# A change to a kernel

A Trainium2 kernel in Tile for eight cores. Each change is traced through the code before it is run; then its result is given, and at the end why.

## The inputs

From the reference program:

~~~python
D_MODEL = 2048
BATCH = 1
SEQ = 256
DEPTH = 1
CHUNK = 64
CONV_WIDTH = 1024
CONV_K = 3
HG_HEADS = 8
HG_DK = 128
HG_DV = 128
HG_WIDTH = HG_HEADS * HG_DK
HG_CHUNK = 16
ATT_HEADS = 8
ATT_DH = 128
ATT_WIDTH = ATT_HEADS * ATT_DH
ATT_LEFT_CHUNKS = 8
BAND = ATT_LEFT_CHUNKS + 1
MAX_REL_DIST = 256
D_FF = 4 * D_MODEL
PLE_DIM = 256
N_BRANCH = 3
EPS = 1e-6
LB_FLOOR = 1e-30
MASK_VALUE = -1e30
IN_COLS = 3 * CONV_WIDTH + 4 * HG_WIDTH + 3 * ATT_WIDTH + N_BRANCH * D_MODEL
kernel_name = "hybrid_gated_conv_hgrn2_chunkattn_encoder"
_drawn_inputs = setup_float32
def setup_float32(seed: int = 0) -> dict:
    key = jax.random.key(0)
    ks = jax.random.split(key, 20)
    f32 = jnp.float32
    def nrm(k, shape, scale):
        return jax.random.normal(k, shape, f32) * scale
    return {
        "x": nrm(ks[0], (BATCH, SEQ, D_MODEL), 1.0),
        "p": nrm(ks[1], (DEPTH, BATCH, SEQ, PLE_DIM), 1.0),
        "w_in": nrm(ks[2], (DEPTH, D_MODEL, IN_COLS), D_MODEL ** -0.5),
        "conv_w": nrm(ks[3], (DEPTH, CONV_K, CONV_WIDTH), CONV_K ** -0.5),
        "hg_lb_logits": nrm(ks[4], (DEPTH, HG_WIDTH), 0.5),
        "hg_norm_g": 1.0 + nrm(ks[5], (DEPTH, HG_DV), 0.02),
        "att_rel_bias": nrm(ks[6], (DEPTH, ATT_HEADS, 2 * MAX_REL_DIST + 1), 0.2),
        "w_branch": nrm(ks[7], (DEPTH, N_BRANCH, CONV_WIDTH, D_MODEL), CONV_WIDTH ** -0.5),
        "w_o": nrm(ks[8], (DEPTH, D_MODEL, D_MODEL), D_MODEL ** -0.5),
        "w_ff1": nrm(ks[9], (DEPTH, D_MODEL, D_FF), D_MODEL ** -0.5),
        "w_ff2": nrm(ks[10], (DEPTH, D_FF, D_MODEL), D_FF ** -0.5),
        "w_ple_in": nrm(ks[11], (DEPTH, PLE_DIM, D_MODEL), PLE_DIM ** -0.5),
        "w_ple_gate": nrm(ks[12], (DEPTH, D_MODEL, D_MODEL), D_MODEL ** -0.5),
        "g_mix": 1.0 + nrm(ks[13], (DEPTH, D_MODEL), 0.02),
        "g_ff": 1.0 + nrm(ks[14], (DEPTH, D_MODEL), 0.02),
        "g_ple": 1.0 + nrm(ks[15], (DEPTH, D_MODEL), 0.02),
        "g_final": 1.0 + nrm(ks[16], (D_MODEL,), 0.02),
    }
def setup_float32(seed=0):
    import zlib
    import numpy as np
    out = dict(_drawn_inputs(seed))
    spreads = {}
    factors = {'hg_norm_g': 8.0, 'att_rel_bias': 4.234, 'g_ff': 3.489, 'g_ple': 8.0, 'g_final': 2.904}
    for name, (base, spread) in spreads.items():
        noise = np.random.default_rng([zlib.crc32(name.encode()), seed]).standard_normal(out[name].shape)
        drawn = base * np.exp(spread * noise) if base else spread * noise
        out[name] = __import__('jax').numpy.asarray(drawn.astype(out[name].dtype))
    for name, factor in factors.items():
        out[name] = (out[name] * factor).astype(out[name].dtype)
    return out
def setup_inputs():
    return {k: jnp.asarray(v).astype(jnp.bfloat16) for k, v in setup_float32(0).items()}
~~~

## The kernel

This version passes the check below.

~~~python
import ml_dtypes
import numpy as np
from concourse import bass, mybir
F32 = mybir.dt.float32
BF = mybir.dt.bfloat16
AF = mybir.ActivationFunctionType
OP = mybir.AluOpType
AX = mybir.AxisListType.X
GROUPS = [list(range(8))]
EPS = 1e-6
LOG_FLOOR = float(np.log(np.float32(1e-30)))
LN_SET = "natural_log_exp_and_others"
TANH_SET = "exp_and_others"
def input_shard_spec():
    c = ("core_a", "core_b", "hbm")
    return {
        "w_branch": (None, None, None, c),
        "w_o": (None, None, c),
        "w_ff1": (None, None, c),
        "w_ff2": (None, c, None),
        "w_ple_in": (None, None, c),
        "w_ple_gate": (None, None, c),
        "conv_w": (None, None, c),
        "att_rel_bias": (None, c, None),
        "g_ff": (None, c),
        "g_ple": (None, c),
        "g_final": (c,),
    }
def _consts():
    s = np.arange(128)[:, None]
    t = np.arange(128)[None, :]
    level = np.where(t > s, np.floor(np.log2(np.maximum(s ^ t, 1))), -1.0)
    level = np.where(s == t, 7.0, level)
    blocks = [(s == t), level, (s + t == 127)]
    return np.concatenate([x.astype(ml_dtypes.bfloat16) for x in blocks], axis=1)
def kernel(tc, ins, outs):
    nc = tc.nc
    out = outs[0]
    PE, V, S, P = nc.tensor, nc.vector, nc.scalar, nc.gpsimd
    w_in = ins["w_in"]
    ET = mybir.EngineType
    SPE, ACT, PEE, POOL, DVE = ET.SP, ET.Activation, ET.PE, ET.Pool, ET.DVE
    with (
        tc.sbuf_pool(name="keep", bufs=1) as kp,
        tc.sbuf_pool(name="wts", bufs=16) as wp,
        tc.sbuf_pool(name="tmp", bufs=2) as tp,
        tc.psum_pool(name="pmm", bufs=5) as pm,
        tc.psum_pool(name="paux", bufs=3) as pa,
    ):
        def keep(shape, dt, name, tag=None):
            return kp.tile(shape, dt, name=name, tag=tag or name)
        def mm_tile(shape, dt=F32):
            return pm.tile(shape, dt, name="mm", tag="mm")
        def aux_tile(shape, dt=F32):
            return pa.tile(shape, dt, name="aux", tag="aux")
        stream = []
        depth = [8.0]
        def sync_dep(a, b):
            tc.add_manual_dep(
                a.ins, b.ins.name, mybir.DependencyInfo(mybir.DependencyClass.Sync, mybir.DependencyReason.DATA),
                reason="order",
            )
        def wload(dst, src, after=None, cost=1.56):
            d = nc.sync.dma_start(out=dst, in_=src)
            if after is not None:
                sync_dep(d, after)
            queued = cost
            for e, c in reversed(stream):
                queued += c
                if queued > depth[0]:
                    sync_dep(d, e)
                    break
            stream.append((d, cost))
        def wtile(c):
            w = wp.tile([128, 2048], BF, name="w", tag="w")
            return w[:].rearrange("p (k c) -> p k c", c=c)
        def load_cols(src, after=None, c=256, parts=1):
            v = wtile(c)
            s3 = src.rearrange("(k p) c -> p k c", p=128)
            n = 2048 // c // parts
            for i in range(parts):
                wload(v[:, i * n:(i + 1) * n], s3[:, i * n:(i + 1) * n], after[i] if isinstance(after, list) else after, 1.56 / parts)
            return v
        yga = [keep([128, 8, 256], BF, f"yga{i}") for i in range(3)]
        rcv = keep([128, 8, 256], BF, "rcv")
        mga = [keep([128, 8, 256], BF, f"mga{t}") for t in range(2)]
        hga = [keep([128, 8, 256], BF, f"hga{t}") for t in range(2)]
        pga = yga[:2]
        h2ga = hga
        h3a = mga
        ssa = [keep([128, 8], F32, f"ssa{t}") for t in range(2)]
        ss2a = [keep([128, 8], F32, f"ss2a{t}") for t in range(2)]
        ss3a = [keep([128, 16], F32, f"ss3a{t}") for t in range(2)]
        shared1 = [x[:] for x in yga + [rcv] + mga + hga + ssa + ss2a + ss3a]
        cst_d = nc.inline_tensor(_consts(), name="consts")
        xt = keep([128, 2, 2048], BF, "xt", "rA")
        ident = keep([128, 128], BF, "ident")
        vecs = keep([24, 128], BF, "vecs")
        ones = keep([128, 128], BF, "ones")
        V.memset(ones[:], 1.0)
        eps = keep([128, 1], F32, "eps")
        V.memset(eps[:], EPS)
        nfl = keep([128, 1], F32, "nfl")
        V.memset(nfl[:], -LOG_FLOOR)
        one1 = keep([128, 1], F32, "one1")
        V.memset(one1[:], 1.0)
        ones_f = keep([128, 256], F32, "ones_f")
        V.memset(ones_f[:], 1.0)
        u = keep([128, 258], F32, "u")
        V.memset(u[:, 0:2], 0.0)
        cst = keep([128, 2, 128], BF, "cst")
        level, anti = cst[:, 0], cst[:, 1]
        mask = keep([128, 8, 128], BF, "mask")
        BT = keep([128, 256], BF, "BT")
        gfin = keep([128, 256], BF, "gfin")
        wpi = keep([128, 2, 256], BF, "wpi")
        pt_in = keep([128, 2, 256], BF, "pt_in")
        xo = keep([128, 2, 256], BF, "xo")
        W = {}
        with (
            tc.manual_schedule(engines={SPE, ACT, PEE, POOL, DVE}),
            tc.collective(replica_groups=GROUPS, shared_outs=shared1, sems=29) as cc,
        ):
            sems = list(cc.sems)
            def bcast(dst, src, acq, **kw):
                sem = sems.pop()
                inc = cc.remote_dma_broadcast_einops(dst, src, remote_sem=sem, **kw)
                cc.wait_inc(sem, inc, acquire=[acq])
            def gather(dst, src):
                bcast(dst, src, dst, repeat="R p f -> S p R f")
            def gather1(dst, src):
                bcast(dst.rearrange("p (r f) -> p r f", r=8), src, dst, repeat="R p f -> S p R f")
            S.preload_act_table_set(LN_SET)
            x3 = ins["x"][0, :, :].rearrange("(t p) c -> p t c", p=128)
            wload(xt[:, :, 0:1024], x3[:, :, 0:1024])
            nc.sync.dma_start(out=ident[:], in_=cst_d[:, 0:128])
            nc.sync.dma_start(out=vecs[0:16, :], in_=ins["g_mix"][0, :].rearrange("(k p) -> k p", p=128))
            pid = nc.sync.partition_id()
            def load_head(n, g):
                v = wtile(128)
                wload(v, w_in[0, :, bass.ds(pid * 128 + g * 1024, 128)].rearrange("(k p) c -> p k c", p=128), cost=2.9)
                W[n] = v
            def load_gate(b, after=None, hks=(0, 1)):
                base = 10240 + 2048 * b
                W.setdefault(("gate", b), [])
                for hk in hks:
                    v = wtile(256)
                    wload(v, w_in[0, hk * 1024:(hk + 1) * 1024, bass.ds(pid * 256 + base, 256)].rearrange("(k p) c -> p k c", p=128), after)
                    W["gate", b].append(v)
            gcol = (pid + 1 + (pid + 5) // 8) * 1024
            def load_grp(p, j):
                W["grp", p, j] = load_cols(w_in[0, j * 512:(j + 1) * 512, bass.ds(gcol + p * 512, 512)], c=512)
            load_grp(0, 0)
            wload(xt[:, :, 1024:2048], x3[:, :, 1024:2048])
            load_grp(0, 1)
            load_grp(0, 2)
            load_head("hf", 4)
            nc.sync.dma_start(out=cst[:], in_=cst_d[:, 128:384].rearrange("p (b t) -> p b t", b=2))
            for lo, src in ((16, ins["g_ff"][0, :]), (18, ins["g_ple"][0, :])):
                nc.sync.dma_start(out=vecs[lo:lo + 2, :], in_=src.rearrange("(k p) -> k p", p=128))
            nc.sync.dma_start(out=vecs[20:23, :], in_=ins["conv_w"][0, :, :])
            nc.sync.dma_start(out=vecs[23:24, :], in_=ins["hg_norm_g"][0, :].rearrange("(o p) -> o p", o=1))
            load_grp(0, 3)
            for j in range(4):
                load_grp(1, j)
            load_gate(2)
            rb_ap = ins["att_rel_bias"][0, 0, :]
            nc.sync.dma_start(out=BT[:], in_=bass.AP(tensor=rb_ap.tensor, offset=rb_ap.offset + 129, ap=[[1, 128], [1, 256]]))
            load_head("cb", 0)
            load_gate(1, None, (0,))
            warm = aux_tile([128, 128])
            for _ in range(30):
                PE.matmul(warm[:], ones[:], ones[:], start=True, stop=True)
            pv = aux_tile([128, 16], BF)
            PE.transpose(pv[:], vecs[0:16, :], ident[0:16, 0:16])
            gmf = keep([128, 16], F32, "gmf")
            V.tensor_copy(gmf[:], pv[:])
            xT = keep([128, 16, 256], BF, "xT", "rX")
            xN = keep([128, 16, 256], BF, "xN", "rX2")
            pss0 = [mm_tile([128, 256]) for _ in range(4)]
            def grp(p, j, pss):
                x_ = xN if p else xT
                kd = [(k, d) for k in range(j * 4, j * 4 + 4) for d in range(4)]
                for k, d in sorted(kd, key=lambda e: e[1]) if j == 3 else kd:
                    PE.matmul(pss[d][:], W["grp", p, j][:, k % 4, d * 128:(d + 1) * 128], x_[:, k, :], start=k == 0, stop=k == 15)
            def transposed(q, t, split):
                pt = aux_tile([128, 4, 128], BF)
                for k in range(4):
                    c = q * 4 + k
                    PE.transpose(pt[:, k, :], xt[:, t, c * 128:(c + 1) * 128], ident[:])
                tt = slice(t * 128, (t + 1) * 128)
                if split:
                    V.tensor_tensor(xT[:, q * 4:q * 4 + split, tt], pt[:, 0:split], gmf[:, q * 4:q * 4 + split].unsqueeze(2).to_broadcast([128, split, 128]), OP.mult)
                for k in range(split, 4):
                    S.activation(xT[:, q * 4 + k, tt], pt[:, k, :], AF.Copy, scale=gmf[:, q * 4 + k:q * 4 + k + 1])
            for q, t, split in ((0, 0, 4), (0, 1, 1), (1, 0, 4), (1, 1, 2)):
                transposed(q, t, split)
            grp(0, 0, pss0)
            for q, t, split in ((2, 0, 4), (2, 1, 1), (3, 0, 4), (3, 1, 2)):
                transposed(q, t, split)
            jj = keep([128, 2048], BF, "junk", "rB")
            dgs = []
            NA = 1024
            for t in range(2):
                ss = tp.tile([128, 2], F32, name="ss")
                V.scalar_tensor_tensor(out=jj[:, NA:], in0=xt[:, t, NA:], scalar=1.0, in1=xt[:, t, NA:], op0=OP.mult, op1=OP.mult, accum_out=ss[:, 1:2])
                V.tensor_scalar(out=ss[:, 1:2], in0=ss[:, 1:2], scalar1=1.0 / 2048, scalar2=EPS, op0=OP.mult, op1=OP.add)
                S.activation(jj[:, 0:NA], xt[:, t, 0:NA], AF.Square, accum_out=ss[:, 0:1])
                st = tp.tile([128, 1], F32, name="st")
                S.activation(st[:], ss[:, 0:1], AF.Ln, bias=ss[:, 1:2], scale=1.0 / 2048)
                r = tp.tile([128, 1], F32, name="r")
                S.activation(r[:], st[:], AF.Exp, scale=-0.5)
                dgs.append(r)
            for t in range(2):
                dg = keep([128, 128], F32, f"dgx{t}")
                V.tensor_scalar(out=dg[:], in0=ident[:], scalar1=dgs[t][:], scalar2=None, op0=OP.mult)
                dgs[t] = dg
            R = keep([128, 256], F32, "R")
            def proj_T(w):
                ps = mm_tile([128, 256])
                for k in range(16):
                    PE.matmul(ps[:], w[:, k, :], xN[:, k, :], start=k == 0, stop=k == 15)
                return ps
            gt = keep([128, 3, 2, 256], F32, "gt")
            def gate_mm(b, cb, ps=None, ks=range(16)):
                ps = ps or mm_tile([128, 256])
                for k in ks:
                    PE.matmul(ps[:], W["gate", b][k // 8][:, k % 8, cb * 128:(cb + 1) * 128], xN[:, k, :], start=k == 0, stop=k == 15)
                return ps
            vT = keep([128, 24], F32, "vT")
            gff, gple, cw = vT[:, 16:18], vT[:, 18:20], vT[:, 20:23]
            ngh = keep([128, 1], F32, "ngh")
            grp(0, 1, pss0)
            grp(0, 2, pss0)
            ps_zr, psR = aux_tile([128, 256]), aux_tile([128, 256])
            for k in range(16):
                if k == 6:
                    for t in range(2):
                        PE.matmul(psR[:, t * 128:(t + 1) * 128], ones_f[:, 0:128], dgs[t][:], start=True, stop=True)
                PE.matmul(ps_zr[:], W["hf"][:, k, :], xT[:, k, :], start=k == 0, stop=k == 15)
            V.tensor_copy(R[:], psR[:])
            for q in range(4):
                P.tensor_tensor(xN[:, q * 4:(q + 1) * 4], xT[:, q * 4:(q + 1) * 4], R[:].unsqueeze(1).to_broadcast([128, 4, 256]), OP.mult)
            ps_z = keep([128, 256], F32, "z")
            V.tensor_tensor(ps_z[:], ps_zr[:], R[:], OP.mult)
            pv2 = aux_tile([128, 24], BF)
            PE.transpose(pv2[:], vecs[:], ident[0:24, 0:24])
            V.tensor_copy(vT[:], pv2[:])
            for l in range(8):
                V.tensor_scalar(out=mask[:, l], in0=level, scalar1=float(l), scalar2=None, op0=OP.is_equal)
            grp(0, 3, pss0)
            az = keep([128, 256], F32, "az")
            ls = keep([128, 256], F32, "ls")
            lk = keep([128, 256], F32, "lk")
            kb = keep([128, 256], BF, "kb")
            Gc = keep([128, 256], F32, "Gc")
            S.activation(az[:], ps_z[:], AF.Abs)
            S.activation(az[:], az[:], AF.Exp, scale=-1.0)
            S.activation(az[:], az[:], AF.Ln, bias=one1[:])
            V.scalar_tensor_tensor(out=ls[:], in0=ps_z[:], scalar=0.0, in1=az[:], op0=OP.min, op1=OP.subtract)
            S.activation(az[:], ls[:], AF.Abs, bias=nfl[:])
            S.activation(az[:], az[:], AF.Exp, scale=-1.0)
            S.activation(az[:], az[:], AF.Ln, bias=one1[:])
            V.tensor_tensor(lk[:], ls[:], ps_z[:], OP.subtract)
            V.scalar_tensor_tensor(out=az[:], in0=ls[:], scalar=LOG_FLOOR, in1=az[:], op0=OP.max, op1=OP.add)
            S.activation(kb[:], lk[:], AF.Exp)
            V.tensor_tensor_scan(Gc[:], ones_f[:], az[:], 0.0, OP.mult, OP.add)
            V.tensor_scalar(out=ngh[:], in0=vT[:, 23:24], scalar1=0.5, scalar2=None, op0=OP.mult)
            snd0 = keep([128, 8, 256], BF, "snd0", "rB")
            for d in range(4):
                V.tensor_tensor(snd0[:, d, :], pss0[d][:], R[:], OP.mult)
            D = keep([128, 8, 256], F32, "D", "rD")
            EX = keep([128, 2, 8, 256], BF, "EX", "rA")
            E, X = EX[:, 0], EX[:, 1]
            def half(a, b, side):
                return a.rearrange("p (n two b) -> p n two b", two=2, b=b)[:, :, side, :]
            for l in range(8):
                b = 1 << l
                edge = half(Gc[:], b, 0)[:, :, b - 1:b].to_broadcast([128, 128 // b, b])
                V.tensor_tensor(half(D[:, l, :], b, 0), edge, half(Gc[:], b, 0), OP.subtract)
                V.tensor_tensor(half(D[:, l, :], b, 1), half(Gc[:], b, 1), edge, OP.subtract)
            def x_side(side, m):
                for l in range(8):
                    b = 1 << l
                    V.tensor_tensor(half(X[:, l, :], b, side), half(E[:, l, :], b, side), half(m, b, side), OP.mult)
            pss1 = [mm_tile([128, 256])] + [aux_tile([128, 256]) for _ in range(3)]
            for j in range(4):
                grp(1, j, pss1)
            S.activation(E[:, 0:4], D[:, 0:4], AF.Exp)
            for d in range(4):
                if d % 2:
                    ev = V.tensor_copy(snd0[:, 4 + d, :], pss1[d][:])
                else:
                    S.copy(snd0[:, 4 + d, :], pss1[d][:])
            S.activation(E[:, 4:8], D[:, 4:8], AF.Exp)
            S.preload_act_table_set(TANH_SET)
            x_side(0, kb[:])
            mark = ev
            load_gate(1, mark, (1,))
            depth[0] = 3.95
            load_gate(0)
            for b in (2, 0, 1):
                W["br", b] = load_cols(ins["w_branch"][0, b, :, :])
            W["o"] = [load_cols(ins["w_o"][0, 0:1024, :])]
            bcast(rcv[:], snd0[:].rearrange("p r t -> p (r t)"), rcv[:], rearrange="R p (S f) -> S p R f")
            r_cc, r_ch, qb, r_hi, r_hg, r_aq, r_ak, r_av = [rcv[:, i, :] for i in range(8)]
            def do_gate(b, cb):
                ps = gate_mm(b, cb)
                S.activation(gt[:, b, cb, :], ps[:], AF.Tanh, scale=0.5)
            def gate_fin(b, cb):
                V.tensor_scalar(out=gt[:, b, cb], in0=gt[:, b, cb], scalar1=0.5, scalar2=0.5, op0=OP.mult, op1=OP.add)
            do_gate(2, 0)
            do_gate(2, 1)
            gate_fin(2, 0)
            V.memset(BT[0:64, 0:64], -1e30)
            qT = keep([128, 256], BF, "qT")
            V.tensor_scalar(out=qT[:], in0=r_aq, scalar1=128.0 ** -0.5, scalar2=None, op0=OP.mult)
            x_side(1, qb)
            pvt = aux_tile([128, 4, 128], BF)
            for n, src in enumerate((r_hi, r_av)):
                for t in range(2):
                    PE.transpose(pvt[:, n * 2 + t, :], src[:, t * 128:(t + 1) * 128], ident[:])
            vv = keep([128, 4, 128], BF, "vv")
            v, v2 = vv[:, 0:2], vv[:, 2:4]
            thg = keep([128, 256], F32, "thg")
            S.activation(thg[:], r_hg, AF.Tanh, scale=0.5)
            sums = keep([128, 2], F32, "sums")
            pss_l, nms = [], []
            for t in range(2):
                n = 128 * (t + 1)
                pss = aux_tile([128, n])
                PE.matmul(pss[:], qT[:, t * 128:(t + 1) * 128], r_ak[:, 0:n], start=True, stop=False)
                if t == 1:
                    PE.matmul(pss[:, 0:128], BT[:, 128:256], anti, start=False, stop=False)
                PE.matmul(pss[:, n - 128:n], BT[:, 0:128], anti, start=False, stop=True)
                nm = tp.tile([128, 1], F32, name="nm")
                V.tensor_reduce(out=nm[:], in_=pss[:], axis=AX, op=OP.max, negate=True)
                pss_l.append(pss)
                nms.append(nm)
            pes = []
            for t in range(2):
                n = 128 * (t + 1)
                pe = tp.tile([128, 256], F32, name="pexp")
                S.activation(pe[:, 0:n], pss_l[t][:], AF.Exp, bias=nms[t][:], accum_out=sums[:, t:t + 1])
                pes.append(pe)
            S.copy(vv[:], pvt[:])
            As = []
            AM = keep([128, 2, 8, 128], BF, "AM", "rB")
            for t in range(2):
                Am = AM[:, t]
                for q4 in range(2):
                    psA = mm_tile([128, 4, 128])
                    for j in range(4):
                        l = q4 * 4 + j
                        if l < 7:
                            xx = X[:, l, t * 128:(t + 1) * 128]
                            PE.matmul(psA[:, j, :], xx, xx, start=True, stop=True)
                        else:
                            PE.matmul(psA[:, j, :], kb[:, t * 128:(t + 1) * 128], qb[:, t * 128:(t + 1) * 128], start=True, stop=True)
                    V.tensor_tensor(Am[:, q4 * 4:(q4 + 1) * 4, :], psA[:], mask[:, q4 * 4:(q4 + 1) * 4, :], OP.mult)
            psx = mm_tile([128, 128])
            PE.matmul(psx[:], X[:, 7, 0:128], X[:, 7, 128:256], start=True, stop=True)
            Ax = keep([128, 128], BF, "Ax")
            S.copy(Ax[:], psx[:])
            S.preload_act_table_set(LN_SET)
            ps_cb = proj_T(W["cb"])
            cbs = keep([128, 256], F32, "ccs")
            S.copy(cbs[:], ps_cb[:])
            Pn = []
            for t in range(2):
                n = 128 * (t + 1)
                ri = tp.tile([128, 1], F32, name="ri")
                V.reciprocal(ri[:], sums[:, t:t + 1])
                pn = keep([128, n], BF, f"pn{t}")
                V.tensor_scalar(out=pn[:], in0=pes[t][:, 0:n], scalar1=ri[:], scalar2=None, op0=OP.mult)
                Pn.append(pn)
            V.tensor_tensor(AM[:, :, 0:4], AM[:, :, 0:4], AM[:, :, 4:8], OP.add)
            V.tensor_tensor(AM[:, :, 0:2], AM[:, :, 0:2], AM[:, :, 2:4], OP.add)
            As = keep([128, 2, 128], BF, "As")
            V.tensor_tensor(As[:], AM[:, :, 0], AM[:, :, 1], OP.add)
            V.scalar_tensor_tensor(out=thg[:], in0=thg[:], scalar=1.0, in1=r_hg, op0=OP.add, op1=OP.mult)
            ps_g10 = gate_mm(1, 0)
            ppt = aux_tile([128, 3, 128], BF)
            PE.transpose(ppt[:, 0, :], Pn[0][:], ident[:])
            PE.transpose(ppt[:, 1, :], Pn[1][:, 0:128], ident[:])
            PE.transpose(ppt[:, 2, :], Pn[1][:, 128:256], ident[:])
            PT = keep([128, 3, 128], BF, "PT")
            S.copy(PT[:], ppt[:])
            V.tensor_tensor(u[:, 2:258], r_cc, r_ch, OP.mult)
            cv = keep([128, 256], F32, "cv")
            V.tensor_scalar(out=cv[:], in0=u[:, 0:256], scalar1=cw[:, 0:1], scalar2=None, op0=OP.mult)
            V.scalar_tensor_tensor(out=cv[:], in0=u[:, 1:257], scalar=cw[:, 1:2], in1=cv[:], op0=OP.mult, op1=OP.add)
            V.scalar_tensor_tensor(out=cv[:], in0=u[:, 2:258], scalar=cw[:, 2:3], in1=cv[:], op0=OP.mult, op1=OP.add)
            ycv = keep([128, 256], BF, "ycv")
            V.tensor_tensor(ycv[:], cv[:], cbs[:], OP.mult)
            pso = aux_tile([128, 256])
            PE.matmul(pso[:, 0:128], v[:, 0, :], As[:, 0], start=True, stop=True)
            PE.matmul(pso[:, 128:256], v[:, 1, :], As[:, 1], start=True, stop=False)
            PE.matmul(pso[:, 128:256], v[:, 0, :], Ax[:], start=False, stop=True)
            osq = keep([128, 256], BF, "osq")
            S.activation(osq[:], pso[:], AF.Square)
            oc = keep([128, 256], F32, "oc")
            V.scalar_tensor_tensor(out=oc[:], in0=pso[:], scalar=ngh[:], in1=thg[:], op0=OP.mult, op1=OP.mult)
            ps_g11 = gate_mm(1, 1, ks=range(4))
            psy = aux_tile([128, 256])
            PE.matmul(psy[:, 0:128], v2[:, 0, :], PT[:, 0, :], start=True, stop=True)
            PE.matmul(psy[:, 128:256], v2[:, 0, :], PT[:, 1, :], start=True, stop=False)
            PE.matmul(psy[:, 128:256], v2[:, 1, :], PT[:, 2, :], start=False, stop=True)
            yatt = keep([128, 256], BF, "yatt")
            mark = S.copy(yatt[:], psy[:])
            def load_f1(q, after=None):
                for kh in range(2):
                    W["f1", q, kh] = load_cols(ins["w_ff1"][0, kh * 1024:(kh + 1) * 1024, q * 256:(q + 1) * 256], after[kh * 2:kh * 2 + 2] if after else None, parts=2)
            W["o"].append(load_cols(ins["w_o"][0, 1024:2048, :], mark))
            nc.sync.dma_start(out=xo[:], in_=ins["x"][0, :, bass.ds(pid * 256, 256)].rearrange("(t p) c -> p t c", p=128))
            gather(yga[2][:], yatt[:])
            gather(yga[0][:], ycv[:])
            psn = aux_tile([128, 256])
            PE.matmul(psn[:], ones, osq[:], start=True, stop=True)
            rs = keep([128, 256], F32, "rs")
            S.activation(rs[:], psn[:], AF.Ln, bias=eps[:], scale=1.0 / 128)
            S.activation(rs[:], rs[:], AF.Exp, scale=-0.5)
            S.preload_act_table_set(TANH_SET)
            yhg = keep([128, 256], BF, "yhg")
            mark = V.tensor_tensor(yhg[:], oc[:], rs[:], OP.mult)
            gather(yga[1][:], yhg[:])
            S.activation(gt[:, 1, 0, :], ps_g10[:], AF.Tanh, scale=0.5)
            gate_mm(1, 1, ps_g11, range(4, 16))
            S.activation(gt[:, 1, 1, :], ps_g11[:], AF.Tanh, scale=0.5)
            gate_fin(2, 1)
            gate_fin(1, 0)
            gate_fin(1, 1)
            do_gate(0, 0)
            do_gate(0, 1)
            gate_fin(0, 0)
            gate_fin(0, 1)
            mts = keep([128, 2, 2, 256], F32, "mts", "rB")
            mt = [mts[:, 0], mts[:, 1]]
            marks = []
            def branch(b, cb, tt, n):
                ps = mm_tile([128, n])
                for k in range(8):
                    PE.matmul(ps[:], W["br", b][:, k, cb * 128:(cb + 1) * 128], yga[b][:, k, tt], start=k == 0, stop=k == 7)
                return ps
            for cb in range(2):
                ps = branch(2, cb, slice(0, 256), 256)
                V.tensor_tensor(mt[0][:, cb], gt[:, 2, cb], ps[:], OP.mult)
            for t in range(2):
                tt = slice(t * 128, (t + 1) * 128)
                m = keep([128, 2, 128], BF, f"mg{t}")
                for cb in range(2):
                    ps = branch(0, cb, tt, 128)
                    V.tensor_tensor(mt[1][:, cb, tt], gt[:, 0, cb, tt], ps[:], OP.mult)
                    V.tensor_tensor(mt[1][:, cb, tt], mt[1][:, cb, tt], mt[0][:, cb, tt], OP.add)
                for cb in range(2):
                    ps = branch(1, cb, tt, 128)
                    tb = tp.tile([128, 128], F32, name="tb")
                    V.tensor_tensor(tb[:], gt[:, 1, cb, tt], ps[:], OP.mult)
                    marks.append(V.tensor_tensor(m[:, cb, :], tb[:], mt[1][:, cb, tt], OP.add))
                    gather(mga[t][:, :, cb * 128:(cb + 1) * 128], m[:, cb, :])
            h1T = []
            sqs = []
            for t in range(2):
                h1 = keep([128, 2, 128], F32, f"h1T{t}")
                hp = keep([128, 256], BF, f"hp{t}")
                sq = keep([128, 2, 128], BF, f"sq{t}")
                for cb in range(2):
                    ps = mm_tile([128, 128])
                    PE.matmul(ps[:], xo[:, t, cb * 128:(cb + 1) * 128], ident[:], start=True, stop=False)
                    for n in range(16):
                        k = (n % 8) * 2 + n // 8
                        PE.matmul(ps[:], W["o"][k // 8][:, k % 8, cb * 128:(cb + 1) * 128], mga[t][:, k // 2, (k % 2) * 128:(k % 2 + 1) * 128], start=False, stop=n == 15)
                    marks.append(V.tensor_scalar(out=hp[:, cb * 128:(cb + 1) * 128], in0=ps[:], scalar1=gff[:, cb:cb + 1], scalar2=None, op0=OP.mult))
                    gather(hga[t][:, :, cb * 128:(cb + 1) * 128], hp[:, cb * 128:(cb + 1) * 128])
                    S.copy(h1[:, cb], ps[:])
                    S.activation(sq[:, cb], ps[:], AF.Square)
                h1T.append(h1)
                sqs.append(sq)
            h1s = []
            for t in range(2):
                hs = keep([128, 2, 2, 128], BF, f"h1s{t}")
                V.tensor_copy(hs[:, 0], h1T[t][:])
                V.tensor_tensor(hs[:, 1], h1T[t][:], hs[:, 0], OP.subtract)
                h1s.append(hs)
            def sumsq(sq, dst, name):
                pss = aux_tile([128, 1])
                for cb in range(2):
                    PE.matmul(pss[:], sq[:, cb, :], ones[:, 0:1], start=cb == 0, stop=cb == 1)
                ssl = keep([128, 1], F32, name)
                V.tensor_copy(ssl[:], pss[:])
                gather1(dst, ssl[:])
            load_f1(0, [mark, None, marks[1], marks[3]])
            load_f1(1, [marks[6], marks[7], marks[7], marks[7]])
            load_f1(2, [marks[7]] * 4)
            load_f1(3)
            nc.sync.dma_start(out=wpi[:], in_=ins["w_ple_in"][0, :, :].rearrange("(k p) c -> p k c", p=128))
            nc.sync.dma_start(out=pt_in[:], in_=ins["p"][0, 0, :, :].rearrange("(t p) c -> p t c", p=128))
            nc.sync.dma_start(out=gfin[:], in_=ins["g_final"][:].rearrange("(o c) -> o c", o=1).to_broadcast([128, 256]))
            depth[0] = 4.7
            for d in range(8):
                W["f2", d] = load_cols(ins["w_ff2"][0, :, d * 256:(d + 1) * 256])
            W["pg"] = [load_cols(ins["w_ple_gate"][0, i * 1024:(i + 1) * 1024, :], parts=2) for i in range(2)]
            sumsq(sqs[0], ssa[0][:], "ssl0")
            rl = keep([128, 4, 2, 128], F32, "rl", "rB")
            ots = keep([128, 2, 2048], BF, "ot", "rD")
            acts = [keep([128, 4, 256], BF, f"act{t}") for t in range(2)]
            def ff1(t, q):
                ps = mm_tile([128, 2, 128])
                for f in range(2):
                    for n in range(16):
                        k = n if q else (n % 8) * 2 + n // 8
                        PE.matmul(ps[:, f, :], W["f1", q, k // 8][:, k % 8, f * 128:(f + 1) * 128], hga[t][:, k // 2, (k % 2) * 128:(k % 2 + 1) * 128], start=n == 0, stop=n == 15)
                r_ = rl[:, (t * 4 + q) % 4]
                S.activation(r_, ps[:], AF.Relu)
                V.tensor_tensor(acts[t][:, q, :], r_.rearrange("p f t -> p (f t)"), ps[:].rearrange("p f t -> p (f t)"), OP.mult)
            R2b = []
            dgr = {}
            def r2_pre(t):
                sst = tp.tile([128, 1], F32, name="sst")
                V.tensor_reduce(out=sst[:], in_=ssa[t][:], axis=AX, op=OP.add)
                V.tensor_scalar(out=sst[:], in0=sst[:], scalar1=1.0 / 2048, scalar2=EPS, op0=OP.mult, op1=OP.add)
                V.reciprocal(sst[:], sst[:])
                dgr[t] = keep([128, 128], F32, f"dgr{t}", ("thg", "hgc")[t])
                V.tensor_scalar(out=dgr[t][:], in0=ident[:], scalar1=sst[:], scalar2=None, op0=OP.mult)
            def r2_mm(t):
                psR = aux_tile([128, 128])
                PE.matmul(psR[:], ones_f[:, 0:128], dgr[t][:], start=True, stop=True)
                R2 = keep([128, 128], F32, f"R2{t}")
                V.tensor_copy(R2[:], psR[:])
                R2b.append(R2)
            h2b, sq2, h2p = {}, {}, {}
            for t in range(2):
                h2b[t] = keep([128, 2, 128], BF, f"h2b{t}")
                sq2[t] = keep([128, 2, 128], BF, f"sq2{t}")
                h2p[t] = keep([128, 2, 128], BF, f"h2p{t}")
            snd = [keep([128, 8, 256], BF, f"snd{t + 1}", f"rS{t}") for t in range(2)]
            def ff2(t, cbs, between=()):
                between = list(between)
                step = 2 // len(cbs)
                for d0 in range(0, 8, step):
                    ps = mm_tile([128, 256])
                    todo = [(d, cb) for d in range(d0, d0 + step) for cb in cbs]
                    for j, (d, cb) in enumerate(todo):
                        for k in range(8):
                            PE.matmul(ps[:, j * 128:(j + 1) * 128], W["f2", d][:, k, cb * 128:(cb + 1) * 128], acts[t][:, k // 2, (k % 2) * 128:(k % 2 + 1) * 128], start=k == 0, stop=k == 7)
                    if step == 1:
                        dst = snd[t][:, d0, :].rearrange("p (d t) -> p d t", d=2)
                    else:
                        dst = snd[t][:, d0:d0 + 2, cbs[0] * 128:(cbs[0] + 1) * 128]
                    V.tensor_tensor(dst, ps[:].rearrange("p (d t) -> p d t", d=2), R2b[t][:].unsqueeze(1).to_broadcast([128, 2, 128]), OP.mult)
                    for g in between.pop(0) if between else ():
                        next(g)
                lo, n = cbs[0] * 128, 128 * len(cbs)
                bcast(pga[t][:, :, lo:lo + n], snd[t][:, :, lo:lo + n], pga[t][:, :, lo:lo + n], rearrange="R p S f -> S p R f")
            def ff2_sum(t, cbs):
                lo, n = cbs[0] * 128, 128 * len(cbs)
                sl = slice(cbs[0], cbs[0] + len(cbs))
                ps = mm_tile([128, len(cbs), 128])
                flat = ps[:].rearrange("p c t -> p (c t)")
                for i in range(2):
                    PE.matmul(flat, ident[:], h1s[t][:, i, sl].rearrange("p c t -> p (c t)"), start=i == 0, stop=False)
                for r in range(8):
                    PE.matmul(flat, ident[:], pga[t][:, r, lo:lo + n], start=False, stop=r == 7)
                for j, cb in enumerate(cbs):
                    V.tensor_scalar(out=h2p[t][:, cb, :], in0=ps[:, j], scalar1=gple[:, cb:cb + 1], scalar2=None, op0=OP.mult)
                gather(h2ga[t][:, :, lo:lo + n], h2p[t][:, sl, :].rearrange("p c t -> p (c t)"))
                S.activation(sq2[t][:, sl], ps[:], AF.Square)
                S.copy(h2b[t][:, sl], ps[:])
            def ff2_add(t, cb):
                lo = cb * 128
                h2 = keep([128, 128], F32, f"h2s{t}{cb}")
                for c in (0, 64):
                    V.tensor_reduce(out=h2[:, c:c + 64], in_=pga[t][:, :, lo + c:lo + c + 64].rearrange("p r c -> p c r"), axis=AX, op=OP.add)
                    yield
                V.tensor_tensor(h2[:], h2[:], h1T[t][:, cb, :], OP.add)
                V.tensor_scalar(out=h2p[t][:, cb, :], in0=h2[:], scalar1=gple[:, cb:cb + 1], scalar2=None, op0=OP.mult)
                gather(h2ga[t][:, :, lo:lo + 128], h2p[t][:, cb, :])
                S.activation(sq2[t][:, cb], h2[:], AF.Square)
                S.copy(h2b[t][:, cb], h2[:])
                yield
            h2n, h2g, plg, psgs, hr = {}, {}, {}, {}, {}
            def h2_back(t):
                sumsq(sq2[t], ss2a[t][:], f"ssl2{t}")
                psh = aux_tile([128, 256])
                for cb in range(2):
                    PE.matmul(psh[:, cb * 128:(cb + 1) * 128], h2b[t][:, cb, :], ident[:], start=True, stop=True)
                h2n[t] = keep([128, 256], F32, f"h2n{t}", ("thg", "hgc")[t])
                h2g[t] = keep([128, 256], F32, f"h2g{t}", ("lk", "Gc")[t])
                V.tensor_tensor(h2n[t][:], psh[:], pls[t][:], OP.add)
            def ple_pre(t):
                V.tensor_tensor(h2g[t][:], h2n[t][:], gfin[:], OP.mult)
            pls = []
            pT = keep([128, 2, 256], BF, "pT")
            def ple_in1():
                ptp = aux_tile([128, 2, 2, 128], BF)
                for kk in range(2):
                    for t in range(2):
                        PE.transpose(ptp[:, kk, t, :], pt_in[:, t, kk * 128:(kk + 1) * 128], ident[:])
                S.copy(pT[:], ptp[:].rearrange("p k t c -> p k (t c)"))
            def ple_in2():
                for t in range(2):
                    psp = aux_tile([128, 256])
                    for kk in range(2):
                        PE.matmul(psp[:], pT[:, kk, t * 128:(t + 1) * 128], wpi[:, kk, :], start=kk == 0, stop=kk == 1)
                    pl = keep([128, 256], F32, f"pls{t}", ("ccs", "cv")[t])
                    S.mul(pl[:], psp[:], 0.5)
                    pls.append(pl)
                    plg[t] = keep([128, 256], F32, f"plg{t}", ("az", "ls")[t])
                    V.tensor_tensor(plg[t][:], pl[:], gfin[:], OP.mult)
            neg_half = keep([128, 1], F32, "neg_half")
            V.memset(neg_half[:], -0.5)
            eps8 = {}
            for sc, n in ((1.0, 16), (4.0, 8)):
                eps8[sc] = keep([128, n], F32, f"eps{n}")
                V.memset(eps8[sc][:], EPS * sc / n)
            def rnorm(src, name, scale=1.0):
                s_ = keep([128, 1], F32, name)
                n = 8 if scale == 4.0 else 16
                jn = keep([128, n], F32, name + "j")
                V.scalar_tensor_tensor(out=jn[:], in0=src, scalar=scale / 2048, in1=eps8[scale][:], op0=OP.mult, op1=OP.add, accum_out=s_[:])
                r_ = keep([128, 1], F32, name + "r")
                P.tensor_tensor(r_[:], s_[:], neg_half[:], OP.pow)
                return r_
            def ple_mm(t, cbs, hs=None):
                if t not in psgs:
                    psgs[t] = mm_tile([128, 256]) if hs is None else [mm_tile([128, 128]) for _ in range(2)]
                for h in [None] if hs is None else hs:
                    for cb in cbs:
                        for r in range(8):
                            k = r * 2 + cb
                            o, w = (psgs[t][:], W["pg"][k // 8][:, k % 8, :]) if hs is None else (psgs[t][h][:], W["pg"][k // 8][:, k % 8, h * 128:(h + 1) * 128])
                            PE.matmul(o, h2ga[t][:, r, cb * 128:(cb + 1) * 128], w, start=cb == 0 and r == 0, stop=cb == 1 and r == 7)
            def ple_hr(t):
                hr[t] = rnorm(ss2a[t][:], f"s2{t}", 4.0)
            def ple_post(t, parts):
                w = 256 // parts
                ssl3 = keep([128, 2], F32, f"ssl3{t}")
                if parts == 1:
                    V.memset(ssl3[:, 1:2], 0.0)
                h3p = keep([128, 256], BF, f"h3p{t}")
                th, ta, h3 = [tp.tile([128, 256], F32, name=n) for n in ("th", "ta", "h3")]
                for i in range(parts):
                    S.activation(th[:, i * w:(i + 1) * w], psgs[t][:] if parts == 1 else psgs[t][i][:], AF.Tanh, scale=hr[t][:])
                yield
                for i in range(parts):
                    c = slice(i * w, (i + 1) * w)
                    V.tensor_tensor(ta[:, c], th[:, c], plg[t][:, c], OP.mult)
                    if t == 0:
                        yield
                    else:
                        V.tensor_tensor(h3[:, c], th[:, c], pls[t][:, c], OP.mult)
                    V.tensor_tensor(h3p[:, c], ta[:, c], h2g[t][:, c], OP.add)
                    gather(h3a[t][:, :, c], h3p[:, c])
                    if t == 0:
                        V.tensor_tensor(h3[:, c], th[:, c], pls[t][:, c], OP.mult)
                        yield
                    V.tensor_tensor(h3[:, c], h3[:, c], h2n[t][:, c], OP.add)
                    yield
                    S.activation(th[:, c], h3[:, c], AF.Square, accum_out=ssl3[:, i:i + 1])
                gather1(ss3a[t][:], ssl3[:])
                yield
            def final_scale(t, s3, lo, hi, e=V):
                h3f = h3a[t][:].rearrange("p r f -> p (r f)")
                if e is V:
                    V.tensor_scalar(out=ots[:, t, lo:hi], in0=h3f[:, lo:hi], scalar1=s3[:], scalar2=None, op0=OP.mult)
                else:
                    S.activation(ots[:, t, lo:hi], h3f[:, lo:hi], AF.Copy, scale=s3[:])
            def store(t, lo, hi, q):
                q.dma_start(out=out[0, t * 128:(t + 1) * 128, lo:hi], in_=ots[:, t, lo:hi])
            ff1(0, 0)
            sumsq(sqs[1], ssa[1][:], "ssl1")
            ff1(1, 0)
            ff1(0, 1)
            r2_pre(0)
            ff1(1, 1)
            r2_mm(0)
            ff1(0, 2)
            r2_pre(1)
            ff1(1, 2)
            r2_mm(1)
            ff1(0, 3)
            ple_in1()
            ff1(1, 3)
            ple_in2()
            ff2(0, (0, 1))
            add0, add1 = ff2_add(0, 0), ff2_add(0, 1)
            ff2(1, (0,), [(), (), (add0,), (add0, add0)])
            ff2(1, (1,), [(add1,), (add1,), (add1,)])
            h2_back(0)
            ff2_sum(1, (0,))
            ple_hr(0)
            ple_pre(0)
            ple_mm(0, (0, 1))
            post0, post1 = ple_post(0, 1), ple_post(1, 2)
            ff2_sum(1, (1,))
            next(post0)
            next(post0)
            next(post0)
            h2_back(1)
            next(post0)
            ple_hr(1)
            ple_pre(1)
            ple_mm(1, (0,), (0, 1))
            ple_mm(1, (1,), (0, 1))
            next(post0)
            next(post1)
            next(post1)
            next(post1)
            s30 = rnorm(ss3a[0][:], "s30")
            next(post1)
            for lo in (0, 512):
                final_scale(0, s30, lo, lo + 512)
                store(0, lo, lo + 512, nc.sync)
            final_scale(0, s30, 1536, 2048, S)
            store(0, 1536, 2048, S)
            s31 = rnorm(ss3a[1][:], "s31")
            final_scale(0, s30, 1024, 1536)
            store(0, 1024, 1536, nc.sync)
            final_scale(1, s31, 0, 512)
            store(1, 0, 512, nc.sync)
            final_scale(1, s31, 1600, 2048, S)
            store(1, 1600, 2048, S)
            final_scale(1, s31, 512, 1600)
            store(1, 512, 1600, nc.sync)
~~~

## The check

Each version is built for the chip and then run in the instruction-level simulator with its race detector on. The run must end, and the outputs must be finite and agree with the reference within bounds. A version can fail by a data race, a semaphore race, a deadlock, NaN or inf, wrong values, a read of memory that it has not written, or a refusal by the build. The simulator fills memory that was never written with NaN and refuses most reads of bytes that still belong to an earlier tile. Tile gives a tile its slot at its first write; tiles of one tag take their slots in the order in which the code first writes them, while other ready work may be reordered; a deadlock over slots is found when the kernel is built.

## Change 1, to the kernel above

~~~diff
--- before.py
+++ after.py
@@ -685,20 +685,21 @@
             ff2(0, (0, 1))
             add0, add1 = ff2_add(0, 0), ff2_add(0, 1)
             ff2(1, (0,), [(), (), (add0,), (add0, add0)])
-            ff2(1, (1,), [(add1,), (add1,), (add1,)])
+            ff2(1, (1,), [(add1,), (add1,)])
+            next(add1)
+            ff2_sum(1, (0,))
             h2_back(0)
-            ff2_sum(1, (0,))
+            ple_mm(0, (0,))
+            ple_pre(0)
+            ff2_sum(1, (1,))
             ple_hr(0)
-            ple_pre(0)
-            ple_mm(0, (0, 1))
+            ple_mm(0, (1,))
             post0, post1 = ple_post(0, 1), ple_post(1, 2)
-            ff2_sum(1, (1,))
+            h2_back(1)
             next(post0)
             next(post0)
+            ple_hr(1)
             next(post0)
-            h2_back(1)
-            next(post0)
-            ple_hr(1)
             ple_pre(1)
             ple_mm(1, (0,), (0, 1))
             ple_mm(1, (1,), (0, 1))
~~~

### Trace

1. The hunk in order:
   - `ff2(1, (1,), ...)` gets two `(add1,)` entries instead of three, and `next(add1)` follows it.
   - `ff2_sum(1, (0,))` moves ahead of `h2_back(0)`, touching tag `mm`, `pga[1]` and `h2ga[1]`.
   - `ple_mm(0, (0, 1))` splits into `(0,)` and `(1,)` around `ple_pre(0)`, `ff2_sum(1, (1,))` and `ple_hr(0)`, touching `psgs[0]` (tag `mm`).
   - `h2_back(1)` moves ahead of the first `next(post0)`, touching tags `aux`, `hgc` and `Gc`.
   - `ple_hr(1)` moves between the second and third `next(post0)`.
   - The block `h2_back(1)`, `next(post0)`, `ple_hr(1)` is removed.

2. Does `add1` still finish? In `ff2_add`, the loop `for c in (0, 64)` yields twice, and a third yield follows `S.copy(h2b[t][:, cb], h2[:])`. `ff2(1, (1,), ...)` has step 2, so d0 is 0, 2, 4, 6. The first two trips pop one `add1` each, the later trips pop nothing, and the explicit `next(add1)` makes three. The gather into `h2ga[0]` columns 128 to 256 and the writes of `sq2[0][:, 1]` and `h2b[0][:, 1]` therefore still precede `h2_back(0)`.

3. Does the earlier `ff2_sum(1, (0,))` read data that has arrived? `ff2(1, (0,), ...)` ends with `bcast(pga[1][:, :, 0:128], ...)`, whose `cc.wait_inc(sem, inc, acquire=[acq])` covers that half. Every sender reaches that broadcast after its own `ff1(1, 3)`, so the later gather into `h2ga[1]`, which is `hga[1]`, cannot overwrite bytes a peer still needs for `ff1`. This closes.

4. Can the split `ple_mm(0, ...)` lose its partial sum or run out of banks? The first call creates `psgs[0]` and starts at cb=0, r=0; the second finds `t in psgs` and stops at cb=1, r=7. In between, `ff2_sum(1, (1,))` takes one other `mm` tile out of five. Clearing accumulation bits covers the bank written, as the Trainium skill's PSUM page states, and `psgs[0]` has a bank of its own. The sum survives and no slot cycle appears.

5. Are the operands of `h2_back(1)` ready? `sq2[1]` and `h2b[1]` are written half by half by the two `ff2_sum(1, ...)` calls, both now earlier. `pls[1]` comes from `ple_in2`. `h2n[1]` reuses tag `hgc` after `dgr[1]`, whose reader was `r2_mm(1)`. `ple_hr(1)` reads `ss2a[1]`, gathered in `h2_back(1)`. These close.

6. How many times is `post0` advanced? For t=0 and parts=1 the generator yields as follows:
   - yield 1 follows the Tanh;
   - yield 2 follows the multiply into `ta`;
   - yield 3 follows `h3p`, its gather and the multiply into `h3`;
   - yield 4 follows the addition of `h2n`;
   - yield 5 follows the Square into `ssl3` and `gather1(ss3a[t][:], ssl3[:])`.

   The old text had three calls, one after `h2_back(1)`, and one after `ple_mm(1, (1,), (0, 1))`: five. The new text has two, one after `ple_hr(1)`, and one after the `ple_mm(1, ...)` pair: four.

7. Does anything else resume it? After that come four `next(post1)` calls and no further `post0`. The generator stays suspended after `V.tensor_tensor(h3[:, c], h3[:, c], h2n[t][:, c], OP.add)`, so the instructions after yield 4 are never emitted. `post1`, with two parts, yields four times and receives four calls, so only `ss3a[0]` loses its writer.

8. Who writes `ss3a[0]` before its read? It is created by `keep([128, 16], F32, ...)` with its own tag and listed in `shared1`; its only printed data writer was that `gather1`. No memset touches it. `rnorm(ss3a[0][:], "s30")` still executes `V.scalar_tensor_tensor(out=jn[:], in0=src, ...)` on all 16 columns. With no gather there is no `wait_inc` either, so nothing blocks and the read happens.

9. What would follow? The unwritten bytes are NaN, so the accumulated `s_`, its pow and the `final_scale(0, s30, ...)` products would be NaN across output rows 0 to 127. The missing broadcast takes one semaphore fewer from `sems` on every core alike, leaving no unmatched wait.

10. The reordering closes in steps 2 to 5. The lost fifth `next(post0)` is certain on every schedule. The first fault expected is the Vector read of never-written `ss3a[0]`; NaN is its consequence, and a report phrased as NaN is the nearest alternative.

Verdict before the run: it reads memory that it has not written, or goes out of bounds (chance of passing: 2 in 100).

### Result

The version read memory that it had not written, or went out of bounds.

~~~text
concourse.bass_interp.WorkerFailure: Worker process crashed during simulation: 1 (exit code 1), 3 (exit code 1), 4 (exit code 1), 5 (exit code 1), 6 (exit code 1), 8 (exit code 1)
Worker 1 raised RuntimeError: Attempt to read data for sbuf tensor ss3a0_121 (id: 18) accessed memory that's uninitialized
(The other workers' errors are in this exception's `raised`, and on stderr.)
~~~

## Trying a fix

Steps 6 to 8 found it: worker 1's uninitialized `ss3a0_121` is `ss3a[0]`, whose `gather1` lies behind the fifth `next(post0)`, while four remain. A repair can supply one more resume before `rnorm(ss3a[0][:], "s30")`; beside the third it keeps the new order.

~~~diff
--- before.py
+++ after.py
@@ -701,4 +701,5 @@
             ple_hr(1)
             next(post0)
+            next(post0)
             ple_pre(1)
             ple_mm(1, (0,), (0, 1))
~~~

Five resumes now reach the Square and the gather into `ss3a[0]` before its read. The fourth needs only `h3` and `h2n[0]`, both written by then. Broadcasts use 28 of the 29 semaphores, and `psgs[0]`, one `ff2_sum` tile and two `psgs[1]` tiles fit five `mm` slots. The remaining risk is a race in the moved calls that the crash hid; every send still follows the receives that protect it, so it is small. Chance of passing: 93 in 100.

The patched version passed the check.

The run confirms that the fifth resume restores the gather and that the moved calls hold no fault the check finds; it says nothing of a chip, where the patched version was not run. The patch cures the fault and gives up no part of the reordering. It only puts the addition of `h2n[0]` ahead of `ple_pre(1)` on Vector. A resume next to the last `next(post0)` would also make five.

## Why change 1 failed

The deciding rule comes from the code: a generator emits what follows its fourth yield only on a fifth `next`. Before the change five `next(post0)` calls stood between `ple_post(0, 1)` and `rnorm(ss3a[0][:], "s30")`, so the gather's `wait_inc` held that read. `wait_inc` makes later accesses of the acquired buffer wait, and it vanished with the gather. A chip would be harmed too: the row scale of rows 0 to 127 would come from whatever SBUF held. Not run.

The trace in hindsight. The forecast before the first run was right, and steps 6 to 8 decided it. The result settles that the read is reached and refused at the read itself, before any NaN could be reported, which step 10 had left as the nearest alternative. The patched version, which keeps the reordering of steps 2 to 5, shows that this order is accepted by the simulator; it settles nothing about the chip.

To carry over. When a change moves or removes `next()` calls on a generator that emits instructions, count its yields against the remaining calls, and check that the code after the last yield that is still reached, here a gather, is not needed by a later reader.
